# A change to a kernel

A Trainium2 kernel in raw Bass. Each change is traced through the code before it is run; then its result is given, and at the end why.

## The inputs

From the reference program:

~~~python
D_MODEL = 2048
BATCH = 1
SEQ = 256
DEPTH = 1
MIX_WIDTH = D_MODEL
ATTN_WIDTH = MIX_WIDTH // 2
LRU_WIDTH = MIX_WIDTH - ATTN_WIDTH
HEAD_DIM = 64
N_Q_HEADS = ATTN_WIDTH // HEAD_DIM
N_KV_HEADS = 4
Q_PER_KV = N_Q_HEADS // N_KV_HEADS
WINDOW = 128
BLOCK = 128
ROPE_THETA = 10000.0
LRU_BLOCK = 64
N_LRU_BLOCKS = LRU_WIDTH // LRU_BLOCK
CONV_WIDTH = 4
CONV_PAD_LEFT = 2
CONV_PAD_RIGHT = CONV_WIDTH - 1 - CONV_PAD_LEFT
LRU_C = 8.0
PEER_HEADS = 8
PEER_QDIM = 256
PEER_HALF = PEER_QDIM // 2
N_KEYS = 128
N_EXPERTS = N_KEYS * N_KEYS
PEER_TOPK = 16
PEER_CHUNK = 128
EPS = 1e-6
NEG = -1e30
Q_COLS = N_Q_HEADS * HEAD_DIM
KV_COLS = N_KV_HEADS * HEAD_DIM
IN_COLS = Q_COLS + 2 * KV_COLS + 2 * LRU_WIDTH
MLA_HEADS = 8
Q_LORA = 512
KV_LORA = 512
QK_NOPE = 128
QK_ROPE = 64
V_DIM = 128
Q_BLOCK = 128
DIL_HEADS = 8
DIL_DIM = 128
DIL_PATTERNS = ((128, 1), (512, 4), (2048, 16))
DIL_BLOCK = 64
N_BRANCH = 2
D_FF = -(-8 * D_MODEL // (3 * 256)) * 256
RMS_EPS = 1e-6
def setup_inputs(seed=0):
    out = dict(first_inputs(seed))
    for name, value in second_inputs(seed + 1).items():
        if name != "x":
            out[name + "_2"] = value
    return out
def setup_inputs(seed=0):
    import zlib
    import numpy as np
    out = dict(_drawn_inputs(seed))
    spreads = {}
    factors = {'sink': 8.0,
     'fwd_ba': 8.0,
     'fwd_bx': 8.0,
     'bwd_ba': 8.0,
     'bwd_bx': 8.0,
     'g_attn_out': 4.418,
     'g_lru_out': 5.018,
     'g_ffn': 8.0,
     'g_mix_2': 2.932,
     'b_gate_2': 8.0,
     'g_cq_2': 8.0,
     'g_ckv_2': 6.142,
     'g_q_nope_2': 8.0,
     'g_q_rope_2': 8.0,
     'g_k_nope_2': 8.0,
     'g_k_rope_2': 8.0,
     'g_q_dil_2': 8.0,
     'g_k_dil_2': 8.0,
     'g_ffn_2': 5.591}
    for name, (base, spread) in spreads.items():
        noise = np.random.default_rng([zlib.crc32(name.encode()), seed]).standard_normal(out[name].shape)
        drawn = base * np.exp(spread * noise) if base else spread * noise
        out[name] = __import__('jax').numpy.asarray(drawn.astype(out[name].dtype))
    for name, factor in factors.items():
        out[name] = (out[name] * factor).astype(out[name].dtype)
    return out
~~~

## The kernel

This version passes the check below. Parts that the changes do not touch are left out, as marked.

~~~python
from contextlib import ExitStack
import math
import numpy as np
import concourse.bass as bass
from concourse import mybir
F32 = mybir.dt.float32
F32R = mybir.dt.float32r
U32 = mybir.dt.uint32
ALU = mybir.AluOpType
ACT = mybir.ActivationFunctionType
AX = mybir.AxisListType
P = 128
S = 256
NB = S // P
D = 2048
KT = D // P
# ... lines 17 to 24 left out
PH = 8
TOPK = 16
NE = PH * TOPK
# ... lines 28 to 40 left out
ROWS = [("sink", NQ), ("g_q_nope_2", NOPE), ("g_q_rope_2", ROPE), ("g_k_nope_2", NOPE),
        ("g_k_rope_2", ROPE), ("g_q_dil_2", 128), ("g_k_dil_2", 128), ("iota", N_KEYS)]
def offsets(table):
    at, out = 0, {}
# ... lines 45 to 50 left out
class Engine:
# ... lines 52 to 54 left out
    def wait(self, *marks):
        for m in marks:
            if m is None:
                continue
            if isinstance(m, list):
# ... lines 60 to 62 left out
            if self.met.get(sem.name, 0) < value:
                self.met[sem.name] = value
                self.steps.append(lambda e, sem=sem, value=value: e.wait_ge(sem, value))
    def do(self, fn, *after):
        self.wait(*after)
        if self.chained and self.count:
            self.wait((self.sem, self.count))
        self.count += 1
        self.steps.append(lambda e: fn(e).then_inc(self.sem, 1))
        return (self.sem, self.count)
    def quiet(self, fn, *after):
        self.wait(*after)
        self.steps.append(fn)
    def mark(self):
        return (self.sem, self.count)
    def dma(self, out, in_, counter, *after):
        self.wait(*after)
        counter[1] += 16
        self.steps.append(lambda e: e.dma_start(out, in_).then_inc(counter[0], 16))
# ... lines 82 to 85 left out
class Side:
    def __init__(self):
        self.live = []
    def add(self, stage, rate=1, delay=0):
        self.live.append([stage, rate, delay])
    def step(self):
        for entry in list(self.live):
# ... lines 93 to 100 left out
        for _ in main:
            self.step()
    def finish(self):
        while self.live:
            self.step()
class Ready(list):
    def __init__(self):
        self.groups = {}
    def put(self, group, mark):
        self.append(mark)
        self.groups.setdefault(group, []).append(mark)
    def of(self, tile):
        return self.groups[tile // 4]
def build(nc, A, G_dram, out):
    ctx = ExitStack()
    with ctx:
# ... lines 117 to 119 left out
        act, dve, pool = (Engine(sem(n), chained=True) for n in ("act_done", "dve_done", "pool_done"))
        base = (nc.sbuf_base + 63) // 64 * 64
        used = {}
        def at(name, offset, shape, dt=F32):
            size = 4 * int(np.prod(shape[1:]))
            used[name] = (offset, offset + size)
            assert base + offset + size <= nc.sbuf_usable_end, (name, offset, size)
            return nc.alloc_sbuf_tensor_at(name, shape, dt, offset=base + offset)
        KB = 1024
# ... lines 129 to 137 left out
        WR = HHL + 32 * KB
        PH0 = WR + 64 * KB
# ... lines 140 to 154 left out
        def columns(n):
            a = small_at[0]
            small_at[0] += n
            assert small_at[0] <= 640, small_at
            return small[:, a:a + n]
# ... lines 160 to 162 left out
        def take(kind, n=None):
# ... lines 164 to 168 left out
            assert False, "all banks are held"
        def pe_wait_bank(i):
            assert bank_free[i] is not None
# ... lines 172 to 179 left out
        class Weights:
# ... lines 181 to 195 left out
            def split(self):
# ... lines 197 to 199 left out
                while self.n_load <= i:
# ... lines 201 to 205 left out
                b = dve.do(lambda e: e.tensor_tensor(lo, raw, hi.bitcast(F32), ALU.subtract),
# ... lines 207 to 210 left out
            def next(self):
                i = self.n_used
                self.n_used += 1
                while self.n_split < min(i + N_SPLIT, len(self.chunks)):
# ... lines 215 to 223 left out
        def gemm_rows(ws, a_hi, a_lo, ready, tiles, n_out, consume, width=BANK):
            per = WCH // width
            for n in range(n_out):
# ... lines 227 to 230 left out
                while c0 < tiles:
# ... lines 232 to 234 left out
                    for b in range(NB):
                        for k in range(k_here):
# ... lines 237 to 239 left out
                            cut = slice(k * width, (k + 1) * width)
                            tok = slice(b * P, (b + 1) * P)
# ... lines 242 to 252 left out
                    yield
        def gemm_cols(ws, a_hi, a_lo, ready, tiles, n_out, consume):
            per = WCH // (P * tiles)
            for n in range(n_out):
# ... lines 257 to 261 left out
                for t in range(tiles):
                    pe.wait(ready.of(t))
                    cut = slice(((n % per) * tiles + t) * P, ((n % per) * tiles + t + 1) * P)
# ... lines 265 to 273 left out
                yield
        def power_mean(ss, n, width, *after):
            v, half, r = columns(n), columns(n), columns(n)
            m = dve.do(lambda e: e.tensor_scalar(v, ss, 1.0 / width, EPS, ALU.mult, ALU.add), *after)
            k = pool.do(lambda e: e.memset(half, -0.5))
            return r, pool.do(lambda e: e.tensor_tensor(r, v, half, ALU.pow), m, k)
        def norm_rows(src, dst, gain, width, *after, blocks=range(NB)):
            marks = []
            for b in blocks:
                ss = columns(1)
                m = act.do(lambda e, b=b, ss=ss: e.activation(dst(b), src(b), ACT.Square, accum_out=ss), *after)
                r, m = power_mean(ss, 1, width, m)
                marks.append(dve.do(lambda e, b=b, r=r: e.scalar_tensor_tensor(
                    out=dst(b), in0=src(b), scalar=r, in1=gain, op0=ALU.mult, op1=ALU.mult), m))
            return marks
        QUARTERS = [slice(q * BANK, (q + 1) * BANK) for q in range(D // BANK)]
        def square_of(b, q, sums, *after):
            cut = QUARTERS[q]
            return act.do(lambda e: e.activation(xn[:, b, cut], x[:, b, cut], ACT.Square,
                                                 accum_out=sums[:, q:q + 1]), *after)
        def norm_to_columns(sums, squared, gain_in, out_marks, hi, lo, *after, free=None):
            scale = {}
            for b in range(NB):
                ss = columns(1)
                m = dve.do(lambda e, ss=ss, b=b: e.tensor_reduce(ss, sums[b], AX.X, ALU.add), squared[b])
                scale[b] = power_mean(ss, 1, D, m)
            return rows_to_columns(scale, [gain_in, *after], out_marks, hi, lo, free=free)
        def rows_to_columns(scale, after, out_marks, hi, lo, before=None, free=None):
            rows_of = [{}, {}]
            def make_rows(q):
                cut = QUARTERS[q]
                for b in range(NB):
                    r, m = scale[b]
                    m = [m, before(b, q) if before else None]
                    rows_of[b][q] = dve.do(lambda e, b=b, r=r: e.scalar_tensor_tensor(
                        out=xn[:, b, cut], in0=x[:, b, cut], scalar=r, in1=g_row[:, cut],
                        op0=ALU.mult, op1=ALU.mult), m, after)
# ... lines 311 to 319 left out
        def flip_steps(out_marks, src, hi, lo, tiles, marks, free=None, plain=None, blocks=range(NB), kind="side",
                       first=0, last=None):
            for t0 in range(first, tiles if last is None else last, 4):
                for b in blocks:
# ... lines 324 to 332 left out
                    tok = slice(b * P, (b + 1) * P)
                    if plain is not None:
# ... lines 335 to 338 left out
                        yield
# ... lines 340 to 342 left out
                    d = dve.do(lambda e, got=got, t0=t0, n=n, tok=tok: e.tensor_tensor(
                        lo[:, t0:t0 + n, tok], got, hi[:, t0:t0 + n, tok].bitcast(F32), ALU.subtract), a)
                    bank_free[i] = [a, d]
                    out_marks.put(t0 // 4, d)
                    yield
        def attention(score, bias, sink, value, dv, dst, sbuf_s, sbuf_pt, state, ready):
            pe.wait(ready)
            halves = []
            for pair in range(2):
# ... lines 352 to 356 left out
                halves.append((i, m))
            got = []
            for pair, (i, m) in enumerate(halves):
                d = bias(sbuf_s, pair, psum[i], m, state["s_free"])
                bank_free[i] = [d]
                got.append(d)
            top, neg, tot, rec = columns(4), columns(4), columns(4), columns(4)
            m = dve.do(lambda e: e.tensor_reduce(top, sbuf_s[:], AX.X, ALU.max), got)
            if sink is not None:
                top2 = columns(4)
# ... lines 367 to 369 left out
            m = dve.do(lambda e: e.tensor_scalar(neg, top2, -1.0, None, ALU.mult), m)
            if sink is not None:
                away, ex, tot2 = columns(4), columns(4), columns(4)
                m = dve.do(lambda e: e.tensor_tensor(away, sink, neg, ALU.add), m)
            yield
            es = None
            for j in range(4):
                es = act.do(lambda e, j=j: e.activation(sbuf_s[:, j, :], sbuf_s[:, j, :], ACT.Exp,
                                                        bias=neg[:, j:j + 1], accum_out=tot[:, j:j + 1]), m)
            if sink is not None:
                es2 = act.do(lambda e: e.activation(ex, away, ACT.Exp), m)
            yield
            copies = []
            for pair in range(2):
# ... lines 384 to 397 left out
                copies.append(c)
            state["s_free"] = [m]
            yield
            if sink is not None:
                inv = dve.do(lambda e: e.tensor_tensor(tot2, tot, ex, ALU.add), es2, es)
            else:
                tot2, inv = tot, es
            inv = dve.do(lambda e: e.reciprocal(rec, tot2), inv)
# ... lines 406 to 415 left out
            d = dve.do(lambda e: e.tensor_tensor(dst, o_ps, rec.unsqueeze(2).broadcast_to([P, 4, dv]), ALU.mult),
                       m, inv, state.get("out_free"))
            bank_free[i] = [d]
            state["out"].append(d)
            yield
        def rope_rows(src, dst, heads, b, tmp, ready, bank_mark=None):
            cos = rope_t[:, b, 0, :].unsqueeze(1).broadcast_to([P, heads, 64])
            sin = rope_t[:, b, 1, :].unsqueeze(1).broadcast_to([P, heads, 64])
            t0, t1 = tmp
            a = dve.do(lambda e: e.tensor_tensor(t0, src, cos, ALU.mult), ready)
            dve.do(lambda e: e.tensor_tensor(t1[:, :, 0:32], src[:, :, 32:64], sin[:, :, 0:32], ALU.mult), ready)
            c = dve.do(lambda e: e.tensor_tensor(t1[:, :, 32:64], src[:, :, 0:32], sin[:, :, 32:64], ALU.mult))
            return c, dve.do(lambda e: e.tensor_tensor(dst, t0, t1, ALU.add), a, c)
        o = PH0
# ... lines 430 to 470 left out
        for _ in range(N_RAW):
# ... lines 472 to 476 left out
        first_sums, h_ready = [columns(1) for _ in range(NB)], Ready()
        m0 = act.do(lambda e: e.activation(xn[:, 0, :], x[:, 0, :], ACT.Square, accum_out=first_sums[0]), x_in[0])
        m1 = dve.do(lambda e: e.tensor_tensor_reduce(
            out=xn[:, 1, :], in0=x[:, 1, :], in1=x[:, 1, :], scale=1.0, scalar=0.0,
            op0=ALU.mult, op1=ALU.add, accum_out=first_sums[1]), x_in[1])
        norm_to_columns(first_sums, [m0, m1], [gain, ident_in], h_ready, h_hi, h_lo)
        act.wait(consts_in)
        dve.wait(consts_in)
        side = Side()
        rec_marks = []
        def take_rec(n, ps, m):
# ... lines 488 to 490 left out
            m = act.do(lambda e: e.activation(c, ps, ACT.Identity, bias=col("conv_b", n), scale=tap(2)), m)
            for w, out_at, in_at in ((0, slice(2, S), slice(0, S - 2)), (1, slice(1, S), slice(0, S - 1)),
                                     (3, slice(0, S - 1), slice(1, S))):
                m = dve.do(lambda e, w=w, o_=out_at, i_=in_at: e.scalar_tensor_tensor(
                    out=c[:, o_], in0=ps[:, i_], scalar=tap(w), in1=c[:, o_], op0=ALU.mult, op1=ALU.add), m)
            rec_marks.append(m)
# ... lines 497 to 499 left out
        def softplus(d):
# ... lines 501 to 503 left out
            m = act.do(lambda e: e.activation(t[0], t[0], ACT.Exp, scale=-1.0), m)
            m = dve.do(lambda e: e.tensor_scalar(t[0], t[0], 1.0, None, ALU.add), m)
            m = act.do(lambda e: e.activation(t[0], t[0], ACT.Ln), m)
            n = dve.do(lambda e: e.tensor_scalar(t[1], lam, -1.0, 0.0, ALU.mult, ALU.max), consts_in)
            m = dve.do(lambda e: e.tensor_tensor(t[1], t[1], t[0], ALU.add), m, n)
            k = dve.do(lambda e: e.tensor_scalar(t[2], t[1], 8.0, None, ALU.mult), m)
            m = dve.do(lambda e: e.tensor_scalar(t[3], t[1], -8.0, None, ALU.mult), m)
            return t[2], t[3], [k, m]
        def recurrence():
# ... lines 513 to 531 left out
            def gates_of_tile(k, free):
# ... lines 533 to 535 left out
                act.do(lambda e: e.activation(R[:, k % 4, :], psum[i][:, 0:S], ACT.Sigmoid, bias=col(ba, n)), m, free)
                a = act.do(lambda e: e.activation(I[:, k % 4, :], psum[i][:, S:2 * S], ACT.Sigmoid, bias=col(bx, n)), m)
# ... lines 538 to 544 left out
            yield
            free = h_ready
            for r, (d, part) in enumerate(rounds):
# ... lines 548 to 553 left out
                yield
# ... lines 555 to 559 left out
                for k in range(4):
                    m_a = act.do(lambda e, k=k, s=s_neg[:, t0 + k:t0 + k + 1]: e.activation(
                        R[:, k, :], R[:, k, :], ACT.Exp, scale=s), m_t)
                yield
                m = dve.do(lambda e: e.tensor_scalar(Q, T, 1.0, None, ALU.add), m_t, free)
                m = dve.do(lambda e: e.reciprocal(Q, Q), m)
                m_q = dve.do(lambda e: e.tensor_tensor(T, T, Q, ALU.mult), m)
                m_c = pool.do(lambda e, t0=t0: e.tensor_tensor(I, I, c_cols[:, t0:t0 + LT // 2, :], ALU.mult), m_i)
                yield
                m_s = act.do(lambda e: e.activation(T, T, ACT.Sqrt, scale=2.0), m_q)
                yield
                m = dve.do(lambda e: e.tensor_tensor(I, I, T, ALU.mult), m_c, m_s)
                for k in range(4):
                    if d == 0:
                        f = dve.do(lambda e, k=k, t0=t0: e.tensor_tensor_scan(
                            h_sum[:, t0 + k, :], R[:, k, :], I[:, k, :], 0.0, ALU.mult, ALU.add), m, m_a)
                    else:
                        f = dve.do(lambda e, k=k: e.tensor_tensor_scan(
                            Q[:, k, ::-1], R[:, k, ::-1], I[:, k, ::-1], 0.0, ALU.mult, ALU.add), m, m_a)
# ... lines 579 to 582 left out
                lru_done.append(f)
# ... lines 584 to 586 left out
                yield
        qkv_marks = {"q": [[], []], "k": [[], []], "v": []}
        def take_qkv(n, b, ps, m):
            n = n - 1
            if n >= 0:
# ... lines 592 to 594 left out
                qkv_marks["q"][b].append(r)
# ... lines 596 to 599 left out
            qkv_marks["k"][b].append(r2)
            v = act.do(lambda e: e.activation(v_rows[:, b, :, :].rearrange("p h d -> p (h d)"), ps[:, 256:512],
                                              ACT.Copy), m)
            qkv_marks["v"].append(v)
# ... lines 604 to 606 left out
        def attention_1(b):
            for g in range(NKV):
                att[b]["out_free"] = list(q_ready.of(2 * g))
                def score(j, ps, g=g):
                    hh = 4 * g + j
                    at_p = slice(HD * (hh % 2), HD * (hh % 2) + HD)
                    return lambda e: e.matmul(ps, q_cols[at_p, hh // 2, b * P:(b + 1) * P],
                                              k_cols[at_p, g, :], start=True, stop=True)
                def bias(sb, pair, ps, m, free):
                    mask = window[:, (1 - b) * P:(1 - b) * P + S].unsqueeze(1).broadcast_to([P, 2, S])
                    return dve.do(lambda e: e.scalar_tensor_tensor(
                        out=sb[:, pair::2, :], in0=ps[:].rearrange("p (j s) -> p j s", j=2),
                        scalar=HD ** -0.5, in1=mask, op0=ALU.mult, op1=ALU.add), m, free, win_in)
                yield from attention(
                    score, bias, row("sink")[:, 4 * g:4 * g + 4],
# ... lines 622 to 624 left out
        def take_gate(n, ps, m):
            m = act.do(lambda e: e.activation(gate_c[:, n, :], ps, ACT.Copy), m, rope_gone)
            gate_marks.append(m)
            return [m]
        gate_marks = []
        side.add(recurrence(), delay=4)
# ... lines 631 to 634 left out
        def flip_q(part):
            marks = [[qkv_marks["q"][b][part]] for b in range(NB)]
            yield from flip_steps(q_ready, lambda b, t: q_rows[:, b, t * P:(t + 1) * P], None, None, NQ // 2,
                                  marks, plain=q_cols, first=4 * part, last=4 * part + 4)
        step = 0
        for _ in gemm_rows(ws, h_hi, h_lo, h_ready, KT, 3, take_qkv):
# ... lines 641 to 645 left out
            if step == 11:
                side.add(attention_1(0))
                side.add(attention_1(1), delay=2)
            side.step()
        rope_gone = [dve.mark()]
        side.add(flip_q(1), delay=1)
        side.beside(gemm_cols(ws, h_hi, h_lo, h_ready, KT, LT, take_gate))
        h_free = [pe.mark()]
        while len(lru_done) < 4:
# ... lines 655 to 658 left out
        m = dve.do(lambda e: e.tensor_tensor(ylru[:], gate_c[:], h_sum[:], ALU.mult), lru_done, m)
        m2 = act.do(lambda e: e.activation(h_sum[:], ylru[:], ACT.Square), m)
# ... lines 661 to 665 left out
        pe.wait(m2, k)
# ... lines 667 to 669 left out
        m = dve.do(lambda e, i=i: e.tensor_scalar(rs_bc[:], psum[i][:, 0:S], 1.0 / LW, EPS, ALU.mult, ALU.add), m3, k)
        bank_free[i] = [m]
        m = act.do(lambda e: e.activation(rs_bc[:], rs_bc[:], ACT.Sqrt), m)
        m = dve.do(lambda e: e.reciprocal(rs_bc[:], rs_bc[:]), m)
        side.step()
        ylru_ready = Ready()
        for t4 in (0, 4):
            for t in range(t4, t4 + 4):
                m1 = dve.do(lambda e, t=t: e.scalar_tensor_tensor(
                    out=ylru[:, t, :], in0=ylru[:, t, :], scalar=col("g_lru_out", t), in1=rs_bc[:],
                    op0=ALU.mult, op1=ALU.mult), m, m2)
            part, to = slice(t4, t4 + 4), slice(T0 + t4, T0 + t4 + 4)
            a = act.do(lambda e, part=part, to=to: e.activation(h_hi[:, to, :], ylru[:, part, :], ACT.Copy), m1, h_free)
            d = dve.do(lambda e, part=part, to=to: e.tensor_tensor(
                h_lo[:, to, :], ylru[:, part, :], h_hi[:, to, :].bitcast(F32), ALU.subtract), a, h_free)
# ... lines 685 to 687 left out
        def add_and_square(sums, squared, *after):
            def consume(n, b, ps, m):
                m = add_to_x(n, b, ps, m)
                squared[b].append(square_of(b, n, sums[b], m, *after))
                return m
            return consume
        g_att = at("g_att", o + 36 * KB, [P, AW])
        y_rows = at("y_rows", SCR, [P, NB, AW])
        g_att_in = sp.dma(g_att[:], A["g_attn_out"], gain_sem, lru_done)
        y_ready = Ready()
        def finish_attention():
            while len(att[0]["out"]) < NKV or len(att[1]["out"]) < NKV:
                yield
            marks = norm_rows(lambda b: q_rows[:, b, :], lambda b: y_rows[:, b, :], g_att[:], AW,
                              att[0]["out"], att[1]["out"], g_att_in, lru_done)
            yield
            yield from flip_steps(y_ready, lambda b, t: y_rows[:, b, t * P:(t + 1) * P], h_hi, h_lo, T0, marks,
                                  free=h_free)
        side.add(finish_attention(), rate=2)
        side.beside(gemm_rows(ws, h_hi[:, T0:KT, :], h_lo[:, T0:KT, :], ylru_ready, LT, D // BANK, add_to_x))
        side.finish()
        gone = [dve.mark(), act.mark(), pe.mark(), pool.mark()]
        gain = load_gain("g_ffn", gone)
        sums, squared = [columns(4) for _ in range(NB)], [[], []]
        for _ in gemm_rows(ws, h_hi, h_lo, y_ready, T0, D // BANK, add_and_square(sums, squared, gone)):
            pass
        h_free = [pe.mark()]
        f_ready = Ready()
        xn_rows = norm_to_columns(sums, squared, gain, f_ready, h_hi, h_lo, free=h_free)
        gone = [gone, h_free]
        acts_free = [gone, gone]
        hid_e = [at("hid_e_hi", PH0, [P, PT, S], F32R), at("hid_e_lo", PH0 + 16 * KB, [P, PT, S], F32R)]
        acts = [at(f"acts{i}", PH0 + (32 + 16 * i) * KB, [P, PT, S]) for i in range(2)]
        g_part = at("g_part", SCR, [P, S, PT])
        o = PH0
        sub_k = at("sub_k", o, [P, 2 * PH, N_KEYS])
        scores1 = at("scores1", o + 8 * KB, [P, 2 * PH, N_KEYS])
        scores0 = at("scores0", o + 16 * KB, [P, 2, N_KEYS])
        qp = [at(f"qp{i}", o + 17 * KB + KB * i, [P, S]) for i in range(2)]
        o += 19 * KB
# ... lines 728 to 737 stand in the diff
        hot1 = [at(f"hot1_{i}", PH0 + 512 * i, [P, N_KEYS]) for i in range(N_HOT)]
        hot2 = [at(f"hot2_{i}", SCR + 16 * KB + 512 * i, [P, N_KEYS]) for i in range(N_HOT)]
        stage = [at(f"g_stage{i}", SCR + 8 * KB * i, [P, PARTS, PT, PT]) for i in range(2)]
        subk_sem = [sem("sub_k_in"), 0]
        subk_in = sp.dma(sub_k[:], A["sub_k"], subk_sem, gone)
        score_marks = {}
        def top16(values, src, indices, after):
            m = dve.do(lambda e: e.max(values[:, 0:8], src), after)
            m = dve.do(lambda e: e.max_index(indices[:, 0:8], values[:, 0:8], src), m)
            m = dve.do(lambda e: e.match_replace(src, values[:, 0:8], src, -3e38), m)
            m = dve.do(lambda e: e.max(values[:, 8:16], src), m)
            return dve.do(lambda e: e.max_index(indices[:, 8:16], values[:, 8:16], src), m)
        def route_half(b, n):
            src = scores0[:, n % 2, :] if b == 0 else scores1[:, n, :]
            return top16(val[:, b, n, :], src, idx[:, b, n, :], [score_marks[n], gone])
        def route_head(b, h):
# ... lines 754 to 780 stand in the diff
        def take_pq(n, ps, m):
            q_in[n] = act.do(lambda e: e.activation(qp[n % 2][:], ps, ACT.Copy), m, qp_free[n % 2])
            return [q_in[n]]
        def score_half(n):
            q, i = qp[n % 2], take("side")
            pe_wait_bank(i)
            pe.wait(q_in[n], subk_in)
            for b in range(NB):
                fn = lambda e, b=b: e.matmul(psum[i][:, b * P:(b + 1) * P], q[:, b * P:(b + 1) * P],
                                             sub_k[:, n, :], start=True, stop=True)
                k = pe.do(fn) if b else pe.quiet(fn)
            qp_free[n % 2] = [k]
            act.do(lambda e: e.activation(scores0[:, n % 2, :], psum[i][:, 0:P], ACT.Copy), k, gone,
                   routed0.get(n - 2))
            c = act.do(lambda e: e.activation(scores1[:, n, :], psum[i][:, P:2 * P], ACT.Copy), k, gone)
            bank_free[i] = [c]
            score_marks[n] = c
# ... lines 798 to 805 stand in the diff
            if n > 1:
                route_0(n - 2)
        score_half(2 * PH - 1)
        route_0(2 * PH - 2)
        route_0(2 * PH - 1)
        scored = pe.mark()
        g_out_sem = [[sem(f"g_out{i}"), 0] for i in range(2)]
        xn_gone, turned = f_ready, {}
        stage_free = [[xn_gone], [xn_gone]]
        g_written, hot_free = [], [[xn_rows, scored] for _ in hot1]
        def turn_choices(b):
            i = take("side")
            pe_wait_bank(i)
            pe.wait(picked_of[b])
            for k in range(3):
                fn = lambda e, k=k: e.transpose(psum[i][:, k * P:(k + 1) * P], picked[:, b, k, :], ident[:])
                m = pe.do(fn) if k == 2 else pe.quiet(fn)
            turned[b] = act.do(lambda e: e.activation(
                by_choice[:, :, b * P:(b + 1) * P], psum[i][:, 0:3 * P].rearrange("p (k q) -> p k q", q=P),
                ACT.Copy), m, scored, list(routed0.values()))
            bank_free[i] = [turned[b]]
        def build_g(b):
            turn_choices(b)
            yield
            iota, hots = row("iota"), {}
            def make_hots(t):
                h = t % N_HOT
                m1 = dve.do(lambda e: e.tensor_scalar(
                    hot1[h][:], iota, by_choice[:, 0, t:t + 1], by_choice[:, 2, t:t + 1],
                    ALU.is_equal, ALU.mult), turned[b], hot_free[h])
                m2 = pool.do(lambda e: e.tensor_scalar(
                    hot2[h][:], iota, by_choice[:, 1, t:t + 1], None, ALU.is_equal), turned[b], hot_free[h])
                hots[t] = [m1, m2]
            def product(t4):
                i, s, at_t = take("side"), t4 // PT % 2, t4 % PT
                pe_wait_bank(i)
                pe.wait(hots[t4 + 3])
                for k in range(4):
                    h = (t4 + k) % N_HOT
                    fn = lambda e, h=h, k=k: e.matmul(
                        psum[i][:, k * P:(k + 1) * P], hot2[h][:], hot1[h][:], start=True, stop=True)
                    m = pe.do(fn) if k == 3 else pe.quiet(fn)
                for k in range(4):
                    hot_free[(t4 + k) % N_HOT] = [m]
                a = act.do(lambda e: e.activation(
                    stage[s][:, :, at_t:at_t + 4, :].rearrange("p a t j -> p t a j"),
                    psum[i][:].rearrange("p (t a j) -> p t a j", t=4, a=PARTS), ACT.Copy), m, stage_free[s])
                bank_free[i] = [a]
                if at_t + 4 == PT:
                    t0 = t4 + 4 - PT
                    w = sp.dma(G_dram[:, :, t0:t0 + PT, :].rearrange("a p t j -> p a t j"), stage[s][:],
                               g_out_sem[s], a)
                    stage_free[s] = [w]
                    g_written.append(w)
            for step in range(P // 8 + 1):
                t = b * P + 8 * step
                if step:
                    product(t - 8)
                    product(t - 4)
                if step < P // 8:
# ... lines 866 to 878 stand in the diff
        def load_g(p, *after):
            return sp.dma(g_part[:].rearrange("p t j -> p (t j)"),
                          G_dram[p].rearrange("p t j -> p (t j)"), g_in_sem, *after)
        def gate_steps(p, g_in, dst, free):
            a_p = acts[p % 2]
            for g in range(PT // 4):
                t4 = slice(4 * g, 4 * g + 4)
                m = dve.do(lambda e, t4=t4: e.tensor_tensor(
                    a_p[:, t4, :], a_p[:, t4, :], g_part[:, :, t4].rearrange("p t j -> p j t"), ALU.mult),
                    g_in, acts_done[p % 2])
                a = act.do(lambda e, t4=t4: e.activation(dst[0][:, t4, :], a_p[:, t4, :], ACT.Copy), m, free)
                d = dve.do(lambda e, t4=t4: e.tensor_tensor(
                    dst[1][:, t4, :], a_p[:, t4, :], dst[0][:, t4, :].bitcast(F32), ALU.subtract), a, free)
                gated[p].put(g, d)
                g_read[p] = m
                acts_free[p % 2] = [a, d]
                yield
        gated, g_read = {p: Ready() for p in range(PARTS)}, {}
        def u_products(p, gating):
            def take_u(n, ps, m):
                m = act.do(lambda e: e.activation(acts[p % 2][:, n, :], ps, ACT.Gelu_apprx_tanh), m,
                           acts_free[p % 2])
                acts_done[p % 2].append(m)
                return [m]
            next(gating, None)
            acts_done[p % 2] = []
            for n, _ in enumerate(gemm_cols(ws, h_hi, h_lo, f_ready, KT, PT, take_u)):
# ... lines 906 to 915 stand in the diff
        gf_row = at("gf_row", PH0 + 32 * KB, [P, D])
        junk = at("junk", PH0 + 40 * KB, [P, BANK])
        gf_sem = [sem("g_final_in"), 0]
        gain_next = load_gain("g_mix_2", routing_gone)
        sx, sy = [columns(4) for _ in range(NB)], [columns(4) for _ in range(NB)]
        squared = [[], []]
        def take_v(n, b, ps, m):
            return add_to_x(n, b, ps, m)
        def take_last_v(n, b, ps, m):
            cut = QUARTERS[n]
            added = add_to_x(n, b, ps, m)
            m = square_of(b, n, sx[b], added, g_read[PARTS - 1])
            m = dve.do(lambda e: e.tensor_tensor(x[:, b, cut], x[:, b, cut], gf_row[:, cut], ALU.mult), m, gf_in)
            squared[b].append(act.do(lambda e: e.activation(junk[:], x[:, b, cut], ACT.Square,
                                                            accum_out=sy[b][:, n:n + 1]), m, junk_free))
            return added
        hid_of = [hid_e] * PARTS
        hid_of[PARTS - 2] = [h_hi, h_lo]
        hid_free = routing_gone
        gating = gate_steps(0, g_in, hid_of[0], hid_free)
        for p in range(PARTS):
            if p + 2 < PARTS:
                u_products(p + 2, gating)
                for _ in gating:
                    pass
            u_end, v_before = pe.mark(), hid_free
            if p + 1 < PARTS:
                g_in = load_g(p + 1, g_read[p])
            if p + 3 == PARTS:
                side.add(gate_steps(p + 1, g_in, hid_of[p + 1], u_end))
            elif p + 2 == PARTS:
                side.add(gate_steps(p + 1, g_in, hid_of[p + 1], v_before))
                junk_free = acts_free[0]
                gf_in = sp.dma(gf_row[:], A["g_final"], gf_sem, junk_free)
            side.beside(gemm_rows(ws, *hid_of[p], gated[p], PT, D // BANK, take_last_v if p + 1 == PARTS else take_v))
            side.finish()
            hid_free = [pe.mark()]
# ... lines 953 to 956 left out
        for b in range(NB):
            tx, ty, ty_r = columns(1), columns(1), columns(1)
            m = dve.do(lambda e, b=b, tx=tx: e.tensor_reduce(tx, sx[b], AX.X, ALU.add), squared[b])
            r, m1 = power_mean(tx, 1, D, m)
            r1.append((r, m1))
            m = dve.do(lambda e, b=b, ty=ty: e.tensor_reduce(ty, sy[b], AX.X, ALU.add), squared[b])
            m = dve.do(lambda e, ty=ty, ty_r=ty_r, r=r: e.scalar_tensor_tensor(
                out=ty_r, in0=ty, scalar=r, in1=r, op0=ALU.mult, op1=ALU.mult), m, m1)
# ... lines 965 to 969 left out
        rows_to_columns(scale, gain_next, h_ready, h_hi, h_lo, before=renew_x, free=[pe.mark()])
# ... lines 971 to 975 left out
        PA = PH0
# ... lines 977 to 992 left out
        def head_norm(src, heads, width, gain_name, dst, ready):
            n = heads * width
            ss = columns(heads)
# ... lines 996 to 998 left out
            m = dve.do(lambda e: e.tensor_reduce(ss, sq, AX.X, ALU.add), a)
            c = dve.do(lambda e: e.tensor_tensor(nt, src, row(gain_name).unsqueeze(1).broadcast_to(
                [P, heads, width]), ALU.mult), a, consts_in)
            r, m = power_mean(ss, heads, width, m)
            d = dve.do(lambda e: e.tensor_tensor(dst, nt, r.unsqueeze(2).broadcast_to([P, heads, width]),
                                                 ALU.mult), m, c)
# ... lines 1005 to 1007 left out
        def take_lat(n, b, ps, m):
            ss = columns(1)
            a = act.do(lambda e: e.activation(sq_tmp[:], ps, ACT.Square, accum_out=ss), m, tmp_free[0])
            r, k = power_mean(ss, 1, QL, a)
            d = dve.do(lambda e: e.scalar_tensor_tensor(
                out=lat_rows[:, b, n, :], in0=ps, scalar=r, in1=g_lat[:, n * QL:(n + 1) * QL],
                op0=ALU.mult, op1=ALU.mult), k, lat_gain)
            lat_marks[b].append(d)
            return [a, d]
        lat_gain = sp.dma(g_lat[:], A["g_lat"], gain_sem, everything)
        for _ in gemm_rows(ws, h_hi, h_lo, h_ready, KT, 2, take_lat):
            pass
        kr_marks = [[], []]
        def take_kr(n, b, ps, m):
# ... lines 1022 to 1026 left out
            kr_marks[b].append(r)
            return [c]
        for _ in gemm_rows(ws, h_hi, h_lo, h_ready, KT, 1, take_kr, width=ROPE):
            pass
        dil_marks = {"q": [[], []], "k": [[], []], "v": []}
        def take_dv(n, b, ps, m):
            d = act.do(lambda e: e.activation(dv_rows[:, b, 4 * n:4 * n + 4, :].rearrange("p h w -> p (h w)"),
                                              ps, ACT.Copy), m, everything)
            dil_marks["v"].append(d)
# ... lines 1036 to 1039 left out
        side.add(flip_steps(kr_ready, lambda b, t: kr_rows[:, b, :, :].rearrange("p a d -> p (a d)"), None, None, 1,
                            kr_marks, free=everything, plain=kr_cols[:].unsqueeze(1)))
# ... lines 1042 to 1044 left out
        def take_uq(n, b, ps, m):
            if n < 2:
                c, d = head_norm(ps.rearrange("p (h w) -> p h w", h=4), 4, NOPE, "g_q_nope_2",
                                 q2_rows[:, b, 4 * n:4 * n + 4, :], m)
                mla_marks["qn"][b].append(d)
# ... lines 1050 to 1052 left out
            mla_marks["qr"][b].append(r)
            return [c]
        for _ in gemm_rows(ws, lat_hi[:, 0:QLT, :], lat_lo[:, 0:QLT, :], lat_ready, QLT, 3, take_uq):
            pass
        def take_ukv(n, b, ps, m):
            if n < 2:
                c, d = head_norm(ps.rearrange("p (h w) -> p h w", h=4), 4, NOPE, "g_k_nope_2",
                                 kn_rows[:, b, 4 * n:4 * n + 4, :], m)
                mla_marks["kn"][b].append(d)
# ... lines 1062 to 1064 left out
            mla_marks["v"].append(d)
# ... lines 1066 to 1069 left out
        for _ in gemm_rows(ws, lat_hi[:, QLT:2 * QLT, :], lat_lo[:, QLT:2 * QLT, :], lat_ready_kv, QLT, 4, take_ukv):
            pass
# ... lines 1072 to 1075 left out
        def mla_flips():
            yield from flip_steps(q2_flipped, lambda b, t: q2_rows[:, b, t, :], None, None, H2, mla_marks["qn"],
                                  free=lat_gone, plain=qn_cols)
            yield from flip_steps(kn_flipped, lambda b, t: kn_rows[:, b, t, :], None, None, H2, mla_marks["kn"],
                                  free=lat_gone, plain=kn_cols)
            yield from flip_steps(mla_ready, lambda b, t: qr_rows[:, b, 2 * t:2 * t + 2, :].rearrange(
# ... lines 1082 to 1084 left out
            side.add(attention_mla(1), delay=2)
# ... lines 1086 to 1091 left out
        def attention_mla(b):
            scale = (NOPE + ROPE) ** -0.5
            for g in range(H2 // 4):
                def score(j, ps, g=g):
                    hh = 4 * g + j
                    at_p = slice(ROPE * (hh % 2), ROPE * (hh % 2) + ROPE)
                    tok = slice(b * P, (b + 1) * P)
# ... lines 1099 to 1101 left out
                def bias(sb, pair, ps, m, free):
                    return dve.do(lambda e: e.tensor_scalar(
                        sb[:, pair::2, :], ps[:].rearrange("p (j s) -> p j s", j=2),
                        scale, None, ALU.mult), m, free)
                yield from attention(score, bias, None,
                                     lambda j, kb, g=g: v2_rows[:, kb, 4 * g + j, :], VD,
                                     o2_rows[:, b, 4 * g:4 * g + 4, :], s2_buf[b], pt2_buf[b], mla[b], mla_ready)
        def take_dil(n, b, ps, m):
# ... lines 1110 to 1112 left out
            assert len(flipped) == 4
            c, d = head_norm(ps.rearrange("p (h w) -> p h w", h=4), 4, 128, ("g_q_dil_2", "g_k_dil_2")[which],
                             dst, [m, flipped])
            dil_marks["qk"[which]][b].append(d)
            return [c]
        side.add(mla_flips(), rate=2)
# ... lines 1119 to 1127 left out
        for _ in flip_steps(dil_ready, lambda b, t: dq_rows[:, b, t, :], None, None, H2, dil_marks["q"],
                            free=mla_gone, plain=dq_cols):
            pass
# ... lines 1131 to 1135 left out
        def dil_flips():
            yield from flip_steps(dil_ready, lambda b, t: dk_rows[:, b, t, :], None, None, H2, dil_marks["k"],
                                  free=mla_gone, plain=dk_cols)
            yield from flip_steps(om_ready, lambda b, t: o2_rows[:, b, t, :], om_hi, om_lo, H2,
# ... lines 1140 to 1142 left out
            side.add(attention_dil(1), delay=2)
        def attention_dil(b):
            for g in range(H2 // 4):
# ... lines 1146 to 1149 left out
                def bias(sb, pair, ps, m, free, g=g):
                    cut = slice((1 - b) * P, (1 - b) * P + S)
                    for j in (pair, pair + 2):
                        slope = 2.0 ** (-8.0 * (4 * g + j + 1) / H2)
                        k = dve.do(lambda e, j=j, slope=slope: e.scalar_tensor_tensor(
                            out=sb[:, j, :], in0=dist[:, 0, cut], scalar=-slope, in1=dist[:, 1, cut],
                            op0=ALU.mult, op1=ALU.add), free, dist_in)
                    return dve.do(lambda e: e.scalar_tensor_tensor(
                        out=sb[:, pair::2, :], in0=ps[:].rearrange("p (j s) -> p j s", j=2),
                        scalar=128 ** -0.5, in1=sb[:, pair::2, :], op0=ALU.mult, op1=ALU.add), m, k)
                yield from attention(score, bias, None,
                                     lambda j, kb, g=g: dv_rows[:, kb, 4 * g + j, :], 128,
                                     o2_rows[:, b, 4 * g:4 * g + 4, :], s2_buf[b], pt2_buf[b], dil[b], dil_ready)
        def take_g0(n, ps, m):
            if n == H2:
                assert len(dil_ready) >= 8
            m = act.do(lambda e: e.activation(g_cols[:, n, :], ps, ACT.Identity, bias=col("b_gate_2", n)),
                       m, list(dil_ready))
            g0_marks.append(m)
            return [m]
        def take_ya(n, ps, m):
            m = dve.do(lambda e: e.tensor_tensor(g_cols[:, n, :], ps, g_cols[:, n, :], ALU.mult), m, g0_sig)
# ... lines 1172 to 1174 left out
        side.add(dil_flips(), rate=2)
        side.beside(gemm_cols(ws, h_hi, h_lo, h_ready, KT, KT, take_g0))
        g0_sig.append(act.do(lambda e: e.activation(g_cols[:], g_cols[:], ACT.Sigmoid), g0_marks))
# ... lines 1178 to 1187 left out
        def take_g1(n, ps, m):
            g1_marks.append(act.do(lambda e: e.activation(g1_cols[:, n, :], ps, ACT.Sigmoid,
                                                          bias=col("b_gate_2", KT + n)), m, att_gone, dil_read))
            return [g1_marks[n]]
        def take_yb(n, ps, m):
            m = dve.do(lambda e: e.tensor_tensor(g1_cols[:, n, :], ps, g1_cols[:, n, :], ALU.mult), m, g1_marks[n])
# ... lines 1194 to 1196 left out
            z_ready.put(n // 4, dve.do(lambda e: e.tensor_tensor(
                h_lo[:, n, :], g_cols[:, n, :], h_hi[:, n, :].bitcast(F32), ALU.subtract), a, h_free))
# ... lines 1199 to 1203 left out
        for _ in gemm_cols(ws, od_hi, od_lo, od_ready, H2, KT, take_yb):
            pass
        gone = [act.mark(), dve.mark(), pe.mark()]
        gain = load_gain("g_ffn_2", gone)
        sums, squared = [columns(4) for _ in range(NB)], [[], []]
        for _ in gemm_rows(ws, h_hi, h_lo, z_ready, KT, D // BANK, add_and_square(sums, squared, gone)):
            pass
# ... lines 1211 to 1221 left out
        for part, tiles in enumerate(FF_PARTS):
            hid_ready, silu_marks = Ready(), {}
            def take_gu(n, ps, m):
# ... lines 1225 to 1228 left out
                d = dve.do(lambda e: e.tensor_tensor(g_tmp[s][:], ps, g_tmp[s][:], ALU.mult), m, silu_marks[i])
                a = act.do(lambda e: e.activation(hid_hi[:, i, :], g_tmp[s][:], ACT.Copy), d, hid_free)
                k = dve.do(lambda e: e.tensor_tensor(hid_lo[:, i, :], g_tmp[s][:], hid_hi[:, i, :].bitcast(F32),
                                                     ALU.subtract), a, hid_free)
# ... lines 1233 to 1235 left out
            for _ in gemm_cols(ws, h_hi, h_lo, f_ready, KT, 2 * tiles, take_gu):
                pass
            def to_x(n, b, ps, m):
                cut = slice(n * BANK, (n + 1) * BANK)
# ... lines 1240 to 1243 left out
            for _ in gemm_rows(ws, hid_hi, hid_lo, hid_ready, tiles, D // BANK, to_x):
                pass
# ... lines 1246 to 1278 left out
def layout(i):
# ... lines 1280 to 1286 left out
    row = {n: i[n][0] for n, _ in ROWS if n != "iota"}
    row["iota"] = np.arange(N_KEYS, dtype=f)
    c["rows"] = np.ascontiguousarray(np.broadcast_to(np.concatenate([row[n] for n, _ in ROWS]), (P, N_ROWS)))
    def every_partition(v):
        return np.ascontiguousarray(np.broadcast_to(v, (P, D)))
# ... lines 1292 to 1294 left out
    c["g_attn_out"] = np.ascontiguousarray(np.broadcast_to(i["g_attn_out"][0], (P, AW)))
    c["g_lat"] = np.ascontiguousarray(np.broadcast_to(
        np.concatenate([i["g_cq_2"][0], i["g_ckv_2"][0]]), (P, 2 * QL)))
    pos = np.arange(S, dtype=f)[:, None]
    def table(inv):
        ang = pos * inv[None, :]
# ... lines 1301 to 1324 left out
    c["sub_k"] = np.ascontiguousarray(sk.reshape(2 * PH, N_KEYS, P).transpose(2, 0, 1))
# ... lines 1326 to 1349 left out
def kernel(**inputs):
    import concourse.bacc as bacc
    from concourse.bass_utils import run_bass_kernel_spmd
# ... lines 1353 to 1357 left out
~~~

## The check

Each version is built for the chip and then run in the instruction-level simulator with its race detector on. The run must end, and the outputs must be finite and agree with the reference within bounds. A version can fail by a data race, a semaphore race, a deadlock, NaN or inf, wrong values, a read of memory that it has not written, or a refusal by the build. The simulator fills memory that was never written with NaN and refuses most reads of bytes that still belong to an earlier tile.

## Change 1, to the kernel above

~~~diff
--- before.py
+++ after.py
@@ -728,10 +728,10 @@
         val = at("val", o, [P, NB, 2 * PH, TOPK])
         idx = at("idx", o + 2 * KB, [P, NB, 2 * PH, TOPK], U32)
         cand = at("cand", o + 4 * KB, [P, TOPK, TOPK])
-        eq = at("eq", o + 5 * KB, [P, TOPK, TOPK])
+        eq = at("eq", PH0 + 48 * KB, [P, PH, TOPK, TOPK])
         best = at("best", o + 6 * KB, [P, NB, PH, TOPK])
         pos = at("pos", o + 7 * KB, [P, NB, PH, TOPK], U32)
-        half_u = [at(f"half_u{i}", o + 8 * KB + 64 * i, [P, TOPK], U32) for i in range(2)]
+        half_u = [at(f"half_u{i}", o + (8 - 3 * i) * KB, [P, PH, TOPK], U32) for i in range(2)]
         picked = at("picked", o + 9 * KB, [P, NB, 3, NE])
         by_choice = at("by_choice", PH0 + 16 * KB, [P, 3, S])
         N_HOT = 16
@@ -754,27 +754,40 @@
             m = dve.do(lambda e: e.tensor_tensor(
                 cand[:], val[:, b, 2 * h, :].unsqueeze(2).broadcast_to([P, TOPK, TOPK]),
                 val[:, b, 2 * h + 1, :].unsqueeze(1).broadcast_to([P, TOPK, TOPK]), ALU.add))
-            m = top16(best[:, b, h, :], cand[:].rearrange("p a b -> p (a b)"), pos[:, b, h, :], [m])
-            yield
-            mine = slice(h * TOPK, (h + 1) * TOPK)
-            g = picked[:, b, 2, mine]
-            tot, rec, neg = columns(1), columns(1), columns(1)
-            k = dve.do(lambda e: e.tensor_scalar(neg, best[:, b, h, 0:1], -1.0, None, ALU.mult), m)
-            k = act.do(lambda e: e.activation(g, best[:, b, h, :], ACT.Exp, bias=neg, accum_out=tot), k)
-            m1 = dve.do(lambda e: e.tensor_scalar(half_u[0][:], pos[:, b, h, :], 4, None, ALU.logical_shift_right), m)
-            m2 = dve.do(lambda e: e.tensor_scalar(half_u[1][:], pos[:, b, h, :], 15, None, ALU.bitwise_and), m)
+            best_of[b].append(top16(best[:, b, h, :], cand[:].rearrange("p a b -> p (a b)"), pos[:, b, h, :], [m]))
+        def pick_choices(b):
+            g = picked[:, b, 2, :].rearrange("p (h k) -> p h k", h=PH)
+            tot, rec = columns(PH), columns(PH)
+            m0 = best_of[b]
+            k = dve.do(lambda e: e.tensor_tensor(
+                g, best[:, b, :, :], best[:, b, :, 0:1].broadcast_to([P, PH, TOPK]), ALU.subtract), m0)
+            k = act.do(lambda e: e.activation(g, g, ACT.Exp), k)
+            m1 = dve.do(lambda e: e.tensor_scalar(half_u[0][:], pos[:, b, :, :], 4, None, ALU.logical_shift_right))
+            m2 = dve.do(lambda e: e.tensor_scalar(half_u[1][:], pos[:, b, :, :], 15, None, ALU.bitwise_and))
             yield
             iota = row("iota")[:, 0:TOPK].unsqueeze(1).broadcast_to([P, TOPK, TOPK])
             for i in range(2):
-                m = dve.do(lambda e, i=i: e.tensor_tensor(
-                    eq[:], half_u[i][:].unsqueeze(2).broadcast_to([P, TOPK, TOPK]), iota, ALU.is_equal), m, m1, m2)
-                m = dve.do(lambda e, i=i: e.tensor_tensor(
-                    eq[:], eq[:], idx[:, b, 2 * h + i:2 * h + i + 1, :].broadcast_to([P, TOPK, TOPK]), ALU.mult), m)
-                m = dve.do(lambda e, i=i: e.tensor_reduce(picked[:, b, i, mine], eq[:], AX.X, ALU.add), m)
+                for h in range(PH):
+                    m = dve.do(lambda e, i=i, h=h: e.tensor_tensor(
+                        eq[:, h, :, :], half_u[i][:, h, :].unsqueeze(2).broadcast_to([P, TOPK, TOPK]), iota,
+                        ALU.is_equal), m1, m2)
+                    if h % 4 == 3:
+                        yield
+                for h in range(PH):
+                    m = dve.do(lambda e, i=i, h=h: e.tensor_tensor(
+                        eq[:, h, :, :], eq[:, h, :, :],
+                        idx[:, b, 2 * h + i:2 * h + i + 1, :].broadcast_to([P, TOPK, TOPK]), ALU.mult))
+                    if h % 4 == 3:
+                        yield
+                m = dve.do(lambda e, i=i: e.tensor_reduce(
+                    picked[:, b, i, :].rearrange("p (h k) -> p h k", h=PH), eq[:], AX.X, ALU.add))
                 yield
-            m = dve.do(lambda e: e.reciprocal(rec, tot), k)
-            picked_of[b].append(dve.do(lambda e: e.tensor_scalar(g, g, rec, None, ALU.mult), m))
+            m = dve.do(lambda e: e.tensor_reduce(tot, g, AX.X, ALU.add), k)
+            m = dve.do(lambda e: e.reciprocal(rec, tot))
+            picked_of[b].append(dve.do(lambda e: e.tensor_tensor(
+                g, g, rec.unsqueeze(2).broadcast_to([P, PH, TOPK]), ALU.mult)))
             yield
+        best_of = [[], []]
         picked_of = [[], []]
         qp_free = [[gone], [gone]]
         q_in, routed0 = {}, {}
@@ -798,8 +811,7 @@
         def route_0(n):
             routed0[n] = route_half(0, n)
             if n % 2:
-                for _ in route_head(0, n // 2):
-                    pass
+                route_head(0, n // 2)
         for n, _ in enumerate(gemm_cols(ws, h_hi, h_lo, f_ready, KT, 2 * PH, take_pq)):
             if n > 0:
                 score_half(n - 1)
@@ -866,13 +878,21 @@
                     for k in range(8):
                         make_hots(t + k)
                 yield
-        def route_block_1():
+        def both_g():
+            yield from build_g(0)
+            while not picked_of[1]:
+                yield
+            yield from build_g(1)
+        def choices():
+            yield from pick_choices(0)
+            side.add(both_g(), delay=1)
             for h in range(PH):
                 for n in (2 * h, 2 * h + 1):
                     route_half(1, n)
                     yield
-                yield from route_head(1, h)
-            side.add(build_g(1))
+                route_head(1, h)
+                yield
+            yield from pick_choices(1)
         ROUTE_RATE = 4
         g_in_sem = [sem("g_in"), 0]
         acts_done = [[], []]
@@ -906,10 +926,11 @@
                 side.step()
                 if n % 4 == 3:
                     next(gating, None)
-        side.add(build_g(0))
-        side.add(route_block_1(), rate=ROUTE_RATE)
-        for p in range(2):
-            u_products(p, iter(()))
+        side.add(choices(), rate=ROUTE_RATE)
+        u_products(0, iter(()))
+        assert picked_of[1]
+        acts_free[1] = list(picked_of[1])
+        u_products(1, iter(()))
         side.finish()
         g_in = load_g(0, g_written)
         routing_gone = [pe.mark(), act.mark(), dve.mark(), pool.mark()]
~~~

### Trace

1. Hunks in order.
 - Allocation: `eq` moves from `o + 5 KB` (1 KB) to `PH0 + 48 KB` with shape [P, 8, 16, 16]. `half_u` becomes two [P, 8, 16] U32 tiles at `o + 8 KB` and `o + 5 KB`.
 - `route_head`: becomes a plain function ending at top16, with marks kept in `best_of`. A new generator `pick_choices(b)` does all eight heads: exp, shift/and, one-hot, reduce, normalise.
 - `route_0`: calls `route_head` directly.
 - `both_g` and `choices` replace `route_block_1`. They touch `picked_of`, `side`, and the side banks through `build_g`.
 - Driver: one `choices()` at rate 4, `u_products(0)`, an assert, `acts_free[1]` replaced, then `u_products(1)`.

2. Bytes, relative to PH0, with o = 19 KB. `val` has 2·16·16·4 = 2 KB and spans 19–21. `idx` spans 21–23, `cand` 23–24, `best` 25–26 and `pos` 26–27. New `half_u0` has 8·16·4 = 512 B, at 27–27.5. `half_u1` is at o + 5 KB = 24–24.5, the old `eq` slot, below `best` at 25. `picked` has 2·3·128·4 = 3 KB and spans 28–31. `by_choice` is 16–19 and `hot1` 0–8. Nothing small collides.

3. New `eq`: 8·256·4 = 8 KB at 48–56. `acts[0]` is 32–48 and `acts[1]` is 48–64 (16·256·4 = 16 KB each, so PT = 16). So `eq` lies entirely inside `acts[1]`, which also bounds the allocation. Two questions follow: is the area free before `eq` is written, and does `acts[1]` wait for the last `eq` read?

4. Before: could an older owner of 48–56 KB still be live? The first `eq` write is on Vector in `pick_choices(0)`. Vector earlier executed `route_half`, whose first op waits on `[score_marks[n], gone]`, and `gone` carries dve, act, pe and pool marks plus `h_free`. The old code let `acts[1]` be written after `gone` alone, so no later tenant was there. The gain row is reloaded at `routing_gone` while `acts[1]` holds data, so it lives elsewhere. This side is ordered.

5. After: the first write of `acts[1]` is `take_u` in `u_products(1)`, an act gelu waiting on `acts_free[p % 2]`, read at call time. That is `list(picked_of[1])`, the final normalise mark of block 1. `Engine.do` chains Vector (`if self.chained and self.count: self.wait(...)`), so this count is reached only after both blocks' `eq` reduces complete. Dropping `gone` from the entry costs nothing, since act waited on `gone` in `score_half` and waits stay in stream order. `u_products(0)` writes only 32–48.

6. Does `assert picked_of[1]` hold? Yields of `pick_choices`: 1 after `half_u`; per i, two in the first h loop (h = 3, 7), two in the second and one after the reduce, so 5, doubled 10; then 1 last. Total 12. `choices` adds 8·(2 + 1) = 24 for block 1. The block 1 append happens after 11 further yields, on call 12 + 24 + 11 + 1 = 48. At four calls per step that is step 12. `u_products(0)` runs `gemm_cols` with n_out = PT = 16 and steps `side` once for each n, so 16 steps. Four spare steps. The body of `Side.step` is left out; rate is taken as calls per step.

7. Generator hand-over. `side.add(both_g(), delay=1)` runs when call 13 resumes `choices`, in step 4. `step` iterates over `list(self.live)`, a copy, so adding is harmless. By then `picked_of[0]` has its mark, so `turn_choices(0)` waits on something real. `both_g` runs 18 yields of `build_g(0)` and polls `while not picked_of[1]`, already true by then. `side.finish()` drains the rest before `g_written` and `routing_gone` are used.

8. Could a wait point forward and hang? Each mark is created when its step is appended. The act gelu of part 1 waits on Vector's last choice op, which depends on the act exp of block 1, appended to act earlier. Vector ops of `make_hots` wait on `turned[b]` and `hot_free`, both issued before. Every dependency points backwards in issue order, so there is no cycle.

9. Unwaited operands in `pick_choices`. The `half_u` ops carry no mark, but `pos` is written by Vector's `max_index` and Vector is chained. The subtract into `g` waits on `m0`, then act exp in place waits on `k`. The sum `tensor_reduce(tot, g, ...)` waits on that exp; reciprocal and multiply follow by the chain. Meanwhile Vector writes only `picked[:, b, 0]` and `[:, b, 1]`, disjoint from slot 2. The skill's VectorE page says same-engine read-after-write needs a semaphore; the chain supplies it.

10. Reader of `picked`: PE in `turn_choices` does `pe.wait(picked_of[b])`. One mark now replaces eight, and it is the last Vector op of the block, after both index reduces, so all three slots are complete. Block 1 writes `[:, 1]` while block 0 is read; disjoint.

11. `by_choice` at 16–19 covers `scores0` and `qp`. The act copy still waits on `scored` and all of `routed0`. Block 1 routing reads `scores1` at 8–16, which neither `hot1` (0–8) nor `by_choice` touches. `hot_free` order is block 0 then block 1, as `product` expects.

12. Shapes. `best[:, b, :, 0:1]` is [P, 8, 1], broadcast to [P, 8, 16]. `pos[:, b, :, :]` matches `half_u` [P, 8, 16]. For head 5, i = 1, `idx[:, b, 11:12, :]` is [P, 1, 16], broadcast to [P, 16, 16]. The reduce takes [P, 8, 16, 16] over X into [P, 8, 16], within the four-dimension operand form on the SBUF page. `rec.unsqueeze(2)` is [P, 8, 1]. All operands are SBUF and start at partition 0.

13. Values. The first one-hot reads `half_u[i][:, h]` = pos >> 4 or pos & 15, times `idx`, summed: one surviving term, as before. Flat position h·16 + k matches the old `mine` slice. exp(best − top) over its sum equals the old bias form. Each head's first best is its maximum, so the exponent is at most 0 and the sum at least 1; no inf.

14. Late binding and columns. Lambdas bind `i` and `h` by default argument; `b`, `g`, `tot`, `rec` and `iota` are locals of each generator call and not rebound. `route_head` uses only its parameters. `best_of` is set before the first call of `route_0`. Columns taken fall from 3·16 = 48 to 2·16 = 32, so the 640 limit is not approached.

15. Weighing. No fault was found. The riskiest new access is `eq` inside `acts[1]`, closed by `acts_free[1] = list(picked_of[1])` with Vector's chain. The next risk is the assert, met at step 12 of 16 unless the unprinted stepping differs. The forecast is that the version passes.

Verdict before the run: it passes the check (chance of passing: 90 in 100).

### Result

The version passed the check.

## Why change 1 passed

A near version failed with a data race:

~~~text
RaceCondition: Single-core race (core 0)
WRITE(acts1_96) without proper synchronization with prior op READ(eq_106) which is DVE instruction #726, but this WRITE is only synchronized with DVE instructions through #720.
Prior Instruction I-7874 : DVE TensorReduce wait:S[dve_done]>=724 out=[dt.float32@picked_111_set+512:[[768, 128], [1, 128]]] in=[dt.float32@eq_106_set:[[2048, 128], [16, 128], [1, 16]]] op=AluOpType.add axis=AxisListType.X  update:S[dve_done]++1
[cut]
~~~

From that version to this one:

~~~diff
--- before.py
+++ after.py
@@ -879,7 +879,12 @@
                         make_hots(t + k)
                 yield
+        def both_g():
+            yield from build_g(0)
+            while not picked_of[1]:
+                yield
+            yield from build_g(1)
         def choices():
             yield from pick_choices(0)
-            side.add(build_g(0), delay=1)
+            side.add(both_g(), delay=1)
             for h in range(PH):
                 for n in (2 * h, 2 * h + 1):
@@ -889,6 +894,5 @@
                 yield
             yield from pick_choices(1)
-            side.add(build_g(1), delay=1)
-        ROUTE_RATE = 3
+        ROUTE_RATE = 4
         g_in_sem = [sem("g_in"), 0]
         acts_done = [[], []]
@@ -924,6 +928,8 @@
                     next(gating, None)
         side.add(choices(), rate=ROUTE_RATE)
-        for p in range(2):
-            u_products(p, iter(()))
+        u_products(0, iter(()))
+        assert picked_of[1]
+        acts_free[1] = list(picked_of[1])
+        u_products(1, iter(()))
         side.finish()
         g_in = load_g(0, g_written)
~~~

The riskiest point is the 8 KB `eq` at `PH0 + 48 * KB`. It occupies the first half of `acts[1]`, at 48–64 KB. `eq` is written and read on Vector, and `take_u` writes `acts[1]` from Scalar, so only a semaphore wait orders the two.

`take_u` waits on `acts_free[p % 2]`. The line `acts_free[1] = list(picked_of[1])` makes that the mark of block 1's last choice op. `Engine.do` chains Vector, so this count implies that every earlier `eq` reduce has completed. `assert picked_of[1]` ensures the list is not empty when it is copied. By count the mark is appended on call 48, which is step 12 of 16 at `ROUTE_RATE = 4`.

The near version looped `for p in range(2)` with `acts_free[1]` still the older `gone`. Its message names `WRITE(acts1_96)` against `READ(eq_106)`, a `TensorReduce` that is DVE instruction #726, while the write was synchronised only through #720. The reduce is the one into `picked`, likely block 1's. At rate 3, call 48 falls in step 16, so issuing the reduce earlier did not help: no wait covered it.

The deciding rule is shown by the message and agrees with the architecture page: engines run in parallel and are ordered only through semaphores.

On a chip. No chip run of this version is shown, and a pass in the simulator leaves that open.

The trace in hindsight. The forecast was right. Steps 3 and 5 decided it: they named the overlap, the wait in `take_u` and the chained Vector count.

Recounted without a difference: 8 KB for `eq`, 16 KB per `acts` tile, 12 yields per `pick_choices`, call 48, step 12 of 16, 18 yields of `build_g`, and 48 columns falling to 32. 

Steps 6 and 7 rested on the omitted body of `Side.step`, read as rate calls per step. The result settles that the assert held. Step 4 leaned partly on what the old code allowed, and the clean race check covers that doubt in the simulator only.

To carry over. When scratch is moved into a buffer that another engine fills later, check that the fill's wait list, or an earlier wait in the filling engine's stream, holds a mark that implies that the last scratch read has completed, such as a later count of the chained engine that reads it, and that this mark already exists when the list is copied.
